# A change to a kernel

A Trainium2 kernel in Tile. Each change is traced through the code before it is run; then its result is given, and at the end why.

## The inputs

From the reference program:

~~~python
D_MODEL = 1024
BATCH = 1
SEQ = 1024
DEPTH = 1
DEC_BATCH = 8
DEC_SEQ = 8
PAST_LEN = 1024
PAGE_SIZE = 128
HEAD_DIM = 64
N_HEADS = D_MODEL // HEAD_DIM
N_KV_HEADS = 4
GQA_GROUP = N_HEADS // N_KV_HEADS
ATTN_W = N_HEADS * HEAD_DIM
KV_W = N_KV_HEADS * HEAD_DIM
WINDOW = 128
BLOCK = 128
CHUNK = 128
GMLP_CH = 128
GMLP_GROUPS = 6
GMLP_W = GMLP_GROUPS * GMLP_CH
D_FF = 2816
CONV_W = 3
EPS = 1e-5
NEG = -1e30
IN_SIZES = (ATTN_W, KV_W, KV_W, GMLP_W, GMLP_W, D_MODEL, D_MODEL)
IN_COLS = ATTN_W + 2 * KV_W + 2 * GMLP_W + 2 * D_MODEL
kernel_name = 'hybrid_swa_sink_gmlp_convffn_step'
_drawn_inputs = setup_inputs
def setup_inputs(seed: int = 0) -> dict:
    key = jax.random.key(seed)
    ks = jax.random.split(key, 24)
    f32 = jnp.float32
    def nrm(k, shape, scale):
        return jax.random.normal(k, shape, f32) * scale
    win_buf = min(WINDOW, PAST_LEN)
    return {
        'x_prompt': nrm(ks[0], (BATCH, SEQ, D_MODEL), 1.0),
        'x_sample': nrm(ks[1], (DEC_BATCH, DEC_SEQ, D_MODEL), 1.0),
        'cache_win_k': nrm(ks[2], (DEPTH, DEC_BATCH, win_buf, N_KV_HEADS, HEAD_DIM), 1.0),
        'cache_win_v': nrm(ks[3], (DEPTH, DEC_BATCH, win_buf, N_KV_HEADS, HEAD_DIM), 1.0),
        'state_conv': nrm(ks[4], (DEPTH, DEC_BATCH, CONV_W - 1, 2 * D_FF), 1.0),
        'norm_mix': 1.0 + nrm(ks[5], (DEPTH, D_MODEL), 0.02),
        'w_in': nrm(ks[6], (DEPTH, D_MODEL, IN_COLS), D_MODEL ** -0.5),
        'sinks': nrm(ks[7], (DEPTH, N_HEADS), 1.0),
        'gmlp_ln_g': 1.0 + nrm(ks[8], (DEPTH, GMLP_W), 0.02),
        'gmlp_ln_b': nrm(ks[9], (DEPTH, GMLP_W), 0.02),
        'gmlp_ws': nrm(ks[10], (DEPTH, GMLP_GROUPS, CHUNK, CHUNK), CHUNK ** -0.5),
        'gmlp_bs': 1.0 + nrm(ks[11], (DEPTH, GMLP_GROUPS, CHUNK), 0.05),
        'w_branch_attn': nrm(ks[12], (DEPTH, ATTN_W, D_MODEL), ATTN_W ** -0.5),
        'w_branch_gmlp': nrm(ks[13], (DEPTH, GMLP_W, D_MODEL), GMLP_W ** -0.5),
        'w_out': nrm(ks[14], (DEPTH, D_MODEL, D_MODEL), D_MODEL ** -0.5),
        'norm_ffn': 1.0 + nrm(ks[15], (DEPTH, D_MODEL), 0.02),
        'w_up': nrm(ks[16], (DEPTH, D_MODEL, 2 * D_FF), D_MODEL ** -0.5),
        'conv_w': nrm(ks[17], (DEPTH, CONV_W, 2 * D_FF), CONV_W ** -0.5),
        'conv_b': nrm(ks[18], (DEPTH, 2 * D_FF), 0.02),
        'w_down': nrm(ks[19], (DEPTH, D_FF, D_MODEL), D_FF ** -0.5),
        'norm_final': 1.0 + nrm(ks[20], (D_MODEL,), 0.02),
    }
def setup_inputs(seed=0):
    import zlib
    import numpy as np
    out = dict(_drawn_inputs(seed))
    spreads = {}
    factors = {'sinks': 24.316,
     'gmlp_ln_g': 24.417,
     'gmlp_ln_b': 24.312,
     'gmlp_bs': 3.139,
     'norm_ffn': 2.866,
     'conv_b': 3.838,
     'norm_final': 25.734}
    for name, (base, spread) in spreads.items():
        noise = np.random.default_rng([zlib.crc32(name.encode()), seed]).standard_normal(out[name].shape)
        drawn = base * np.exp(spread * noise) if base else spread * noise
        out[name] = __import__('jax').numpy.asarray(drawn.astype(out[name].dtype))
    for name, factor in factors.items():
        out[name] = (out[name] * factor).astype(out[name].dtype)
    return out
~~~

## The kernel

This version passes the check below. Parts that the changes do not touch are left out, as marked.

~~~python
from contextlib import ExitStack
import concourse.bass as bass
import concourse.tile as tile
from concourse import mybir
F32 = mybir.dt.float32
F32R = mybir.dt.float32r
I32 = mybir.dt.int32
AF = mybir.ActivationFunctionType
ALU = mybir.AluOpType
AX = mybir.AxisListType
PSUM = bass.MemoryType.PSUM
DRAM = bass.MemoryType.DRAM
P = 128
D = 1024
KD = 8
NS = 64
NPR = 1024
T = NS + NPR
HT = T // 2
NKV = 4
NH = 16
NG = 6
GW = 768
# ... lines 24 to 28 left out
def layer(tc, a):
    nc = tc.nc
    V, S, G, PE = nc.vector, nc.scalar, nc.gpsimd, nc.tensor
    def split(hi, lo, src, pin=False):
        for x in (S.copy(hi, src), V.tensor_sub(lo, src, hi.bitcast(F32))):
            if pin:
                tc.keep_in_program_order(x)
    def scale_split(hi, lo, src, by):
        S.activation(hi, src, AF.Copy, scale=by)
        V.scalar_tensor_tensor(lo, src, by, hi.bitcast(F32), ALU.mult, ALU.subtract)
    with ExitStack() as top:
        dram = top.enter_context(tc.tile_pool(name="dram", bufs=1, space=DRAM))
        x1d = [dram.tile([P, T], F32, name=f"x1d_{c}") for c in range(KD)]
        zd = [[dram.tile([P, 594], F32, name=f"zd_{f}_{e}") for e in range(2)] for f in range(FEW)]
        td = [dram.tile([P, 7, HT], F32, name=f"td_{i}") for i in range(NFF // 2)]
        cst = top.enter_context(tc.tile_pool(name="cst", bufs=1))
# ... lines 45 to 51 left out
        S.copy(warm, eps)
        gains = cst.tile([P, 3, KD], F32, name="c_gains")
        nc.scalar.dma_start(gains, a["gains"])
        ones = cst.tile([P, P], F32, name="c_ones")
        V.memset(ones, 1.0)
        ident = cst.tile([P, P], F32, name="c_ident")
        class Weights:
            def __init__(self, pool, raws, slots):
                self.pool, self.raws = pool, raws
                self.rings, self.n_slot, self.left = [(pool, slots)], 0, None
# ... lines 62 to 68 stand in the diff
            def add_pair(self, a_, b_, spread=False):
                if spread:
                    self.in_place.add(len(self.items))
                self.units += [(len(self.items), j) for j in (SPREAD if spread else range(7))]
                self.items.append(((a_, b_), KD, None))
            def add_own(self, load, src):
                self.units.append((len(self.items), "own"))
                self.items.append(((load,), 4, src))
            def add_pre(self, src, k):
                self.units.append((len(self.items), "pre"))
                self.items.append(((None,), k, src))
            def slot(self, pairs=False):
                rings = self.rings if pairs else self.rings[:1]
                at = self.n_slot % sum(n for _, n in rings) if pairs else 0
# ... lines 83 to 87 left out
            def half(self, pairs):
                if self.left is None or self.left[0] != pairs:
# ... lines 90 to 92 left out
                _, h, l = self.left
# ... lines 94 to 103 left out
            def load(self, upto):
                while self.loaded < min(upto, len(self.items)):
                    srcs, k, _ = self.items[self.loaded]
                    ts = []
                    if srcs[0] is None:
                        srcs = ()
                    elif callable(srcs[0]):
                        ts.append(srcs[0]())
                        srcs = ()
                    for src in srcs:
                        t = self.pool.tile([P, KD, P], F32, name="wraw", bufs=self.raws)
                        self.last = nc.sync.dma_start(t[:, 0:k, :], src[:, 0:k, :])
                        ts.append(t)
                    self.raw[self.loaded] = ts
                    self.loaded += 1
            def start(self, places):
                for i, place in enumerate(places):
                    self.raw[i] = [self.pool.tile([P, KD, P], F32, name="wraw", bufs=self.raws)]
                self.loaded = self.emitted = self.used = len(places)
                self.first = places
            def load_part(self, i, lo, hi):
                self.last = nc.sync.dma_start(self.raw[i][0][:, lo:hi], self.items[i][0][0][:, lo:hi])
            def split_part(self, i, lo, hi):
                h, l = self.first[i]
                split(h[:, lo:hi], l[:, lo:hi], self.raw[i][0][:, lo:hi])
                if hi == KD:
                    self.raw.pop(i)
            def total(self, name):
                if name not in self.sums:
                    ta, tb = self.raw[self.units[self.emitted][0]]
# ... lines 134 to 136 left out
                    if name in ("s2", "s4") and self.units[self.emitted][0] in self.in_place:
                        t = x
                    else:
                        t = self.sm.tile([P, 4, P], F32, name="ws", bufs=2)
# ... lines 141 to 143 left out
            def emit(self, upto):
                while self.emitted < min(upto, len(self.units)):
                    i, j = self.units[self.emitted]
                    _, k, dest = self.items[i]
                    if j not in ("own", "pre") and dest and not dest[0]():
                        break
                    self.load(i + 1)
                    t = self.raw[i][0] if j != "pre" else None
                    if j == "pre":
                        h, l = self.slot() if k > 4 else self.half(True)
                        for e, to in enumerate((h, l)):
                            self.last = nc.sync.dma_start(to[:, 0:k].bitcast(F32), dest[:, e])
                    elif j == "own":
                        h, l = self.half(False)
                        split(h, l, dest(t))
# ... lines 159 to 164 stand in the diff
                        split(h[:, 0:k], l[:, 0:k], t[:, 0:k, :])
                    else:
                        h, l = self.half(j != "half")
                        src = t[:, 0:k, :]
                        if j != "half":
                            tb = self.raw[i][1]
                            src = (lambda: t[:, 0:4], lambda: self.total("s1"),
                                   lambda: self.total("s2"), lambda: self.total("s4"),
                                   lambda: self.total("s3"), lambda: t[:, 4:8],
                                   lambda: tb[:, 4:8])[j]()
                        split(h, l, src)
                    self.made[self.emitted] = (h, l)
                    self.emitted += 1
                    if self.emitted == len(self.units) or self.units[self.emitted][0] != i:
                        self.raw.pop(i)
                        self.sums = {}
            def get(self, ahead=1, loads=3):
# ... lines 182 to 189 left out
                return self.made.pop(u)
        def mm3(ps, chunks, w, hs, k0, k1, nk):
            wh, wl = w
            for k in range(k0, k1):
                ah, al = hs[k]
                for i, (u, v) in enumerate(((wh, ah), (wh, al), (wl, ah))):
                    for lo, c0, c1 in chunks:
                        PE.matmul(ps[:, lo:lo + c1 - c0], u[:, k, :], v[:, c0:c1],
                                  start=(k == 0 and i == 0), stop=(k == nk - 1 and i == 2))
        W = Weights(top.enter_context(tc.tile_pool(name="wp", bufs=2)), 4, 4)
        W.sm = top.enter_context(tc.tile_pool(name="sm", bufs=2))
# ... lines 201 to 203 left out
        def right(stack, name, bufs=1):
            return stack.enter_context(tc.tile_pool(name=name, bufs=bufs, side="right", reuse_waits="tile"))
        def combine(t4, b11, b12, b21, b22, eng=G):
            eng.tensor_sub(t4[:, 0], b11, b12)
            eng.tensor_sub(t4[:, 2], b22, b12)
            V.scalar_tensor_tensor(t4[:, 1], t4[:, 2], -1.0, b11, ALU.mult, ALU.subtract)
            V.scalar_tensor_tensor(t4[:, 3], t4[:, 1], -1.0, b21, ALU.mult, ALU.subtract)
        def wt(i):
            return a["wt"][i].rearrange("p (k c) -> p k c", c=P)
        class Chain:
            def __init__(self, g, tx, ps, keeps, places, spread=False):
                self.g, self.n2, self.tx = g, (288, 256)[g], tx[g]
                self.ps, self.keeps, self.places, self.spread = ps, keeps, places, spread
                self.bank, self.kept = {}, {}
            def keep(self, name, src, by=1.0):
# ... lines 219 to 221 left out
                else:
                    S.activation(t, src, AF.Copy, scale=by)
                self.kept[name] = t
            def put(self, e, half, op, x, y):
                for to, lo, hi in self.places(e, half):
                    op(to, pick(x, to, lo, hi), pick(y, to, lo, hi))
            def product(self, j, w):
# ... lines 229 to 231 left out
                first = name not in self.bank
                if first:
                    self.bank[name] = self.ps.tile([P, 512], F32, name="st")[:, :self.n2]
                ps = self.bank[name]
                wh, wl = w
                for kk in range(4):
                    th, tl = (x[:, (0, 1, 2, 6, 3, 5, 4)[j]] for x in self.tx[kk])
                    for i, (u, v) in enumerate(((wh, th), (wh, tl), (wl, th))):
                        PE.matmul(ps, u[:, kk, :], v, start=first and kk + i == 0,
                                  stop=kk == 3 and i == 2, skip_group_check=True)
# ... lines 242 to 246 left out
                elif j == 2:
                    self.keep("u", ps)
                    if self.spread:
                        G.tensor_sub(kept["n"], kept["n"], kept["u"])
                        self.put(1, 1, G.tensor_sub, kept["n"], kept["5"])
                elif j == 3:
                    self.put(0, 1, V.tensor_add, kept["u"], ps)
                elif j == 4:
                    self.keep("n", ps, -1.0)
                    if not self.spread:
                        self.put(1, 1, G.tensor_sub, kept["n"], kept["5"])
                elif j == 5:
                    self.put(0, 0, V.tensor_add, kept["1"], ps)
                elif self.spread:
                    for to, lo, hi in self.places(1, 0):
                        V.scalar_tensor_tensor(to, pick(ps, to, lo, hi), -1.0, pick(kept["u"], to, lo, hi),
                                               ALU.mult, ALU.subtract)
                else:
                    for to, lo, hi in self.places(1, 0):
                        S.activation(to, pick(ps, to, lo, hi), AF.Copy, scale=-1.0)
# ... lines 267 to 269 left out
        groups = [dict(g=0, n=576, off=0, soff=NS, base=192, mbase=448, blk0=0,
                       chunks=[(192, 0, 320), (512, 320, 576)],
                       toks=[("s", 0), *((i, NS + P * i) for i in range(4))]),
                  dict(g=1, n=512, off=576, soff=0, base=0, mbase=0, blk0=4,
                       chunks=[(0, 0, 512)], toks=[(4 + i, P * i) for i in range(4)])]
# ... lines 275 to 278 left out
        vsd = dr("vsd", [NS, 256])
        qsd = dr("qsd", [P, KD, NS])
# ... lines 281 to 283 left out
        vd = [dr(f"vd{i}", [P, NKV, P]) for i in range(7)]
        v3d = dr("v3d", [P, 256])
        dvd = [None, *(dr(f"dvd{i}", [P, NKV, P]) for i in range(1, 8))]
        gvd = {name: dr(f"gvd{name}", [P, GW]) for gr in groups for name, _ in gr["toks"]}
        vnd = [dr(f"vnd{gr['g']}", [P, NG, len(gr["toks"]), P]) for gr in groups]
        t1d = [dr(f"t1d{kk}", [P, 7, 256]) for kk in range(4)]
        sd_ = [[dr(f"sd{g}{c}", [P, n]) for c in range(NG)] for g, n in ((0, 576), (1, 512))]
        msd = [dr(f"msd{c}", [P, 576]) for c in range(KD)]
        upd = [[dr(f"upd{f}_{j}", [P, 2, 4, P]) for j in range(7)] for f in range(NPRE)]
# ... lines 293 to 298 left out
        with ExitStack() as ph1:
            c1 = ph1.enter_context(tc.tile_pool(name="c1", bufs=1))
# ... lines 301 to 305 left out
            def stage(n):
                return stg.tile([P, 576], F32, name="stg")[:, :n]
            late = {}
            def load_late():
# ... lines 310 to 316 left out
                w2 = c1.tile([NS, NG, NS], F32, name="c_wss")
                w2r = stg.tile([P, 576], F32, name="stg")[:NS, :NG * NS]
                nc.sync.dma_start(w2r, a["wss"])
                m2 = stg.tile([P, 576], F32, name="stg")[:NS, :NG * NS].bitcast(I32)
# ... lines 321 to 325 left out
            wide = {}
            def dest256(key, half):
                def ready():
                    return "pool" in wide and (key[1] == 0 or "again" in wide)
                def go():
                    if half == 0:
                        wide[key] = tuple(wide["pool"].tile([P, KD, 256], F32R, name=x, bufs=2)
                                          for x in ("w2h", "w2l"))
                    h, l = wide[key]
# ... lines 335 to 337 left out
            for key in (("gv", 0, 0), ("gv", 0, 1), ("v", 0), ("gv", 0, 2), ("gv", 1, 0), ("gv", 1, 1)):
                for i in range(2):
                    W.add(wt(V0 + i if key[0] == "v" else GV0 + 2 * key[2] + i), KD, dest256(key, i))
            for (kind, c, d), gs in seq:
                W.add_pair(wt(a_tiles[kind][0] + c), wt(a_tiles[kind][1] + d), len(gs) == 1)
            for c in range(8):
                W.add(a["wpb"][c].rearrange("p (k c) -> p k c", c=P), NG)
            for at in (PA0, PA0, WO0, WO0):
                for c in range(8):
                    W.add(wt(at + c), KD)
            order = [*range(FEW, 9), 0, *range(9, 15), 1, *range(15, NFF), 2]
            for f in range(NPRE):
                for j in SPREAD:
                    W.add_pre(upd[f][j], 4)
            early = set(range(NPRE, FEW))
            for f in [*range(NPRE, FEW), *order]:
                W.add_pair(wt(UP0 + f), wt(UP0 + NFF + f), f in early)
# ... lines 355 to 360 left out
            def dn_unit(j, i):
                wp_, wq = wt(DN0 + half_p[i]), wt(DN0 + half_q[i])
                def a22():
                    t = own_tile("a22", i)
                    W.last = nc.sync.dma_start(t, wq[:, 4:8])
# ... lines 366 to 369 left out
                def add(to, x, y):
                    tc.keep_in_program_order(V.tensor_add(to, x, y))
                    return to
                none = lambda: None
                return {5: (lambda: W.raw_part(wq[:, 0:4]), lambda t: t),
                        0: (lambda: W.raw_part(wp_), first),
# ... lines 376 to 378 left out
                        1: (lambda: W.raw_part(wp_[:, 4:8]), lambda t: add(t, t, own["a22", i])),
                        3: (lambda: W.raw_part(wq[:, 0:4]), lambda t: add(t, t, own["s2", i]))}[j]
            for j in DN_ORDER:
                for i in range(NFF // 2):
                    W.add_own(*dn_unit(j, i))
            rstg = [c1.tile([P, len(gr["toks"])], F32, name=f"rst{gr['g']}") for gr in groups]
            lnst = c1.tile([P, 9, 3, 6], F32, name="lnst")
            pso = ExitStack()
            psa = pso.enter_context(tc.tile_pool(name="psa", bufs=7, space=PSUM))
            def bank():
                return psa.tile([P, 512], F32, name="st")
# ... lines 390 to 397 stand in the diff
                acc, n, toks = rsg[g], groups[g]["n"], groups[g]["toks"]
                for lo, hi in ((0, 320), (320, n)) if g == 0 else ((0, n),):
                    ps = bank()
                    for i, (name, at) in enumerate(toks):
                        m = NS if name == "s" else P
                        if lo <= at < hi:
                            PE.matmul(ps[:, at - lo:at - lo + m], rstg[g][0:m, i:i + 1].to_broadcast([m, P]),
                                      ident[0:m, 0:m], start=True, stop=True)
                    S.copy(acc[:, lo:hi], ps[:, 0:hi - lo])
            pa0, hs0o, th0, xro = ExitStack(), ExitStack(), ExitStack(), ExitStack()
            gvp = pa0.enter_context(tc.tile_pool(name="gvp", bufs=4))
            hp1 = pa0.enter_context(tc.tile_pool(name="hs1", bufs=1))
            wide["pool"] = pa0.enter_context(tc.tile_pool(name="wide", bufs=2))
            hp0 = right(hs0o, "hs0")
            rsg = [pool.tile([P, gr["n"]], F32, name=f"rs{gr['g']}") for gr, pool in zip(groups, (c1, hp1))]
            hs = [[], []]
            def h_of(g, k, x):
                n = groups[g]["n"]
                hh, hl = ((hp0, hp1)[g].tile([P, n], F32R, name=f"h{y}{k}") for y in "hl")
                for s in (slice(0, 320), slice(320, n)) if k == g == 0 else (slice(0, n),):
                    scale_split(hh[:, s], hl[:, s], x[:, s], gains[:, 0, k:k + 1])
                hs[g].append((hh, hl))
            def mm_tok(ps, g, lo, w, k):
                (ah, al), (wh, wl) = hs[g][k], w
# ... lines 422 to 456 stand in the diff
                if key in (("v", 1), ("gv", 1, 2)):
                    wide[key] = wide[key[0], 0, *key[2:]]
# ... lines 459 to 471 stand in the diff
            for _ in range(9):
                PE.matmul(idle[:, 0:P], ones, ones, start=True, stop=True)
            xk = [hp0.tile([P, 576], F32, name=f"x{k}") for k in range(KD)]
            places = [dest256(("gv", 0, 0), i)[1]() for i in range(2)]
            W.start([p[2:] for p in places])
            toks0 = groups[0]["toks"]
            nc.sync.dma_start(xk[0][:, 0:320], a["xt"][0:P, 0:320])
            for x, parts in enumerate((((0, 0, 2), (1, 0, 2)), (), ((0, 2, 4), (1, 2, 4)),
                                       ((0, 4, KD),), ((1, 4, KD),), (), (), ())):
                for part in parts:
                    W.load_part(*part)
                if x:
                    dma = load_x(groups[0], x, xk[x])
                else:
                    nc.sync.dma_start(xk[0][:, 320:576], a["xt"][0:P, 320:576])
            ps5 = [bank()[:, :256] for _ in toks0]
            for k, x in enumerate(xk):
                for part in ([(0, 0, 2), (1, 0, 2)], [], [(0, 2, 4), (1, 2, 4)], [],
                             [(0, 4, KD), (1, 4, KD)], [], [], [])[k]:
                    W.split_part(*part)
                h_of(0, k, x)
                for kx in () if k == 0 else (0, 1) if k == 1 else (k,):
                    for i, (_, lo) in enumerate(toks0):
                        mm_tok(ps5[i], 0, lo, wide["gv", 0, 0], kx)
# ... lines 496 to 501 stand in the diff
            with tc.issue_after(dma.ins):
                load_late()
            def first_out():
                stats_tok(0)
                for i in range(len(toks0)):
                    gv_out(0, i, 0, ps5[i])
            def x_job(k):
                def go():
                    x = stage(512)
# ... lines 511 to 519 left out
            tokens(0, ("gv", 0, 1), lambda i, ps: gv_out(0, i, 1, ps), jobs, first_out)
            tokens(0, ("v", 0), lambda i, ps: v_out(0, i, ps), jobs)
            stats_all(0)
            tokens(0, ("gv", 0, 2), lambda i, ps: gv_out(0, i, 2, ps), jobs)
# ... lines 524 to 533 left out
            def sums_of(g, kk):
                x_in(4 * g + kk + 1)
                n2, x = groups[g]["n"] // 2, xin.pop(4 * g + kk)
                for e in range(2):
                    k = kk + 4 * e
                    V.scalar_tensor_tensor(x[:, e], x[:, e], gains[:, 0, k:k + 1], rsg[g], ALU.mult, ALU.mult)
# ... lines 540 to 542 left out
            def t0_job(kk):
                def go():
                    first, t4, rest = sums_of(0, kk)
                    txa[0][kk] = th, tl = tuple(t0h.tile([P, 7, 288], F32R, name=f"t{y}{kk}") for y in "hl")
                    split(th[:, 0], tl[:, 0], first)
                    split(th[:, 1:5], tl[:, 1:5], t4)
                    split(th[:, 5:7], tl[:, 5:7], rest)
# ... lines 550 to 561 left out
            wide["again"] = True
            W.emit(W.used + 2)
            for p3 in (2, 0, 1):
                tokens(1, ("gv", 1, p3), lambda i, ps: gv_out(1, i, p3, ps), jobs)
# ... lines 566 to 575 left out
            def t1_load(i):
                if i < len(t1_list):
                    kk, lo, hi = t1_list[i]
                    x = t1_raw[i] = stage(512).rearrange("p (h c) -> p h c", h=2)[:, :hi - lo]
                    nc.sync.dma_start(x, t1d[kk][:, lo:hi])
            def t1_split(i):
                def go():
                    kk, lo, hi = t1_list[i]
                    th, tl = (t[:, lo:hi] for t in txa[1][kk])
                    x = t1_raw.pop(i)
                    tc.keep_in_program_order(S.copy(th, x))
                    V.tensor_sub(tl, x, th.bitcast(F32))
                    t1_load(i + 3)
                return go
            t1_all = [t1_split(i) for i in range(len(t1_list))]
            jobs = [lambda: [t1_load(i) for i in range(3)], none, none] + [
                lambda i=i: [go() for go in t1_all[i:i + 2]] for i in (0, 2)] + t1_all[4:]
            lno = ExitStack()
            def ln_scale(g):
                n = len(groups[g]["toks"])
# ... lines 596 to 602 stand in the diff
            def ln_job(g, i):
                def go():
                    if "lnp" not in late:
                        lnp = late["lnp"] = poola("ln", 1, lno)
                        for x in ("lng", "lnb"):
                            late[x] = lnp.tile([P, GW], F32, name=x)
# ... lines 609 to 621 stand in the diff
                    S.activation(v, v, AF.Identity, bias=late["mr"][:, 5 * g + i:5 * g + i + 1],
                                 scale=late["sd"][:, 5 * g + i:5 * g + i + 1])
                    V.tensor_mul(v, v, late["lng"])
                    V.tensor_add(v, v, late["lnb"])
                    nc.sync.dma_start(vnd[g][:, :, i], v.rearrange("p (g c) -> p g c", c=P))
                    if name == "s":
                        nc.sync.dma_start(a["gvs"], v[0:NS])
                return go
            lns = [ln_job(gr["g"], i) for gr in groups for i in range(len(gr["toks"]))]
            def mix_first():
                lno.close()
                mp = late["mp"] = poola("mix", 1, mxo)
                for x in ("wst", "bsb"):
                    late[x] = mp.tile([P, NG, P], F32, name=x)
                    nc.sync.dma_start(late[x], a[x])
                G.affine_select(late["wst"], late["wst"], [[0, NG], [1, P]], ALU.is_ge, 0.0, base=0,
                                channel_multiplier=-1)
            def mix_samples():
                mp = late["mp"]
                late["sm"] = mp.tile([P, NG, NS], F32, name="sm")
                ps = psa.tile([P, 512], F32, name="mx", bufs=1)
                for c in range(NG):
                    if c % 3 == 0:
                        v = stage(3 * P)[:NS].rearrange("p (c k) -> p c k", c=3)
                        nc.sync.dma_start(v, vnd[0][0:NS, c:c + 3, 0])
                    PE.matmul(ps[:, NS * c:NS * c + NS], v[:, c % 3], late["wss"][:, c, :], start=True, stop=True)
                V.tensor_add(late["sm"].rearrange("p c (b t) -> p c b t", t=8),
                             ps[:, 0:NG * NS].rearrange("p (c b t) -> p c b t", c=NG, t=8),
                             late["bsb"][:, :, None, 0:8].to_broadcast([P, NG, 8, 8]))
            mixin = {}
            def mix_load(i):
                if i < 2 * NG:
# ... lines 654 to 656 left out
                    nc.sync.dma_start(vn, vnd[g][:, c, 1 - g:5 - g])
                    gu = stage(n)
                    nc.sync.dma_start(gu, gud[c][:, gr["off"]:gr["off"] + n])
                    mixin[i] = vn, gu
            def mix_job(g, c):
                def go():
# ... lines 663 to 665 left out
                    vn, gu = mixin.pop(NG * g + c)
                    t, bsc = stage(n), late["bsb"][:, c:c + 1, :]
                    if has_s:
                        V.tensor_mul(t[:, 0:NS], late["sm"][:, c], gu[:, 0:NS])
                    ps = psa.tile([P, 512], F32, name="mx", bufs=1)
                    for i in range(4):
                        PE.matmul(ps[:, P * i:P * i + P], vn[:, i], late["wst"][:, c, :],
# ... lines 673 to 680 left out
            def a_finish(pair, g, zs):
                kind, c, d = pair
                off, n = groups[g]["off"], groups[g]["n"]
                for e, (x, z) in enumerate(zip((c, d), zs)):
                    if kind == "q":
                        S.activation(z, z, AF.Copy, scale=0.125)
# ... lines 687 to 692 left out
                        if g == 0:
                            nc.sync.dma_start(qsd[:, x], z[:, 0:NS])
                        continue
                    if kind == "k":
                        q = late["qk"].tile([P, 2, 576], F32R, name="q", bufs=2)[:, :, :n]
                        split(q[:, 0], q[:, 1], z)
                        nc.sync.dma_start(kd[x][:, :, off:off + n], q.bitcast(F32))
                        if g == 0:
                            nc.sync.dma_start(a["ksn"][:, x], z[:, 0:NS])
# ... lines 702 to 704 left out
                    if kind == "gu":
                        S.activation(z, z, AF.Gelu_apprx_tanh)
                    elif kind == "g":
                        S.activation(z, z, AF.Sigmoid)
                    to = {"gu": gud, "g": sgd[e]}[kind][x]
                    nc.sync.dma_start(to[:, off:off + n], z)
# ... lines 711 to 713 left out
            def load_s(g, c):
                if c < NG:
                    s_raw[c] = stage(groups[g]["n"])
                    nc.sync.dma_start(s_raw[c], sd_[g][c])
            def split_s(g, pool, c, pin=False):
                x = pool.tile([P, 2, groups[g]["n"]], F32R, name=f"s{g}{c}")
                split(x[:, 0], x[:, 1], s_raw.pop(c), pin)
                ss[g].append((x[:, 0], x[:, 1]))
            def prepare_samples():
# ... lines 723 to 725 left out
                def samples():
                    smp["qs"] = qs = sq.tile([P, 2, 8, 2, 4, 8], F32, name="qs")
                    smp["kn"] = sq.tile([P, 2, NS], F32, name="kn")
                    smp["vs"] = sq.tile([NS, 2 * P], F32, name="vs")
                    smp["m"] = sp.tile([P, P + 4 * NS], I32, name="msamp")
                    G.memset(qs, 0.0)
                    f = stage(KD * NS).rearrange("p (c t) -> p c t", t=NS)
                    for to, src in ((f, qsd), (smp["kn"], a["ksn"]), (smp["vs"], vsd), (smp["m"], a["msamp"])):
                        nc.sync.dma_start(to, src)
                    for c in range(KD):
                        kv = c // 2
                        r = 64 * (kv % 2)
                        for par in range(2):
                            G.tensor_copy(qs[r:r + 64, kv // 2, :, kv % 2, 2 * (c % 2) + par, :],
                                          f[64 * par:64 * par + 64, c].rearrange("p (b t) -> p b t", t=8))
                def cache(name, src, i):
                    def go():
                        t = sp.tile([P, 8, P], F32, name="cache", bufs=3)
                        nc.sync.dma_start(t, a[src][i])
                        smp[name].append(t)
# ... lines 746 to 758 left out
            def operands(gr, kv):
                def go():
                    if kv == NKV:
# ... lines 762 to 765 left out
                    at, nk = ((NS, 512), (448, 640))[g]
# ... lines 767 to 775 left out
            def prepare(gr):
# ... lines 777 to 780 left out
                gr["vst"], gr["dvst"] = {}, {}
                def value(name, src, i):
                    def go():
                        t = gr[name][i] = vp.tile([P, NKV, P], F32R, name=f"{name}{i}")
# ... lines 785 to 787 left out
                return [operands(gr, 0)] * (1 - g) + [value("vst", vd, vs[0])] + [
                    x for i in range(len(ds)) for x in (
                        [value("vst", vd, vs[i])] * (i > 0) + [value("dvst", dvd, ds[i])])] + [operands(gr, 1)]
            done, prep, qko = [], [], ExitStack()
            late["qk"] = poola("qk", 1, qko)
            for at, (pair, gs) in enumerate(seq):
# ... lines 794 to 805 left out
                for j in range(7):
                    w = W.get(3, 1 if j < 4 else 4 if at == len(seq) - 1 else 2)
                    for ch in chains:
                        ch.product(j, w)
                    if done:
                        done.pop(0)()
# ... lines 812 to 821 left out
            psp = ph1.enter_context(tc.tile_pool(name="psp", bufs=1, space=PSUM, reuse_waits="tile"))
# ... lines 823 to 827 left out
            actp.append(bo[0].enter_context(tc.tile_pool(name="act0", bufs=1, reuse_waits="tile")))
# ... lines 829 to 856 left out
                            V.tensor_mul(t, t, st["ps"][:, base:base + n])
# ... lines 858 to 883 left out
            def attention(gr, pieces):
                g, n, off, soff = gr["g"], gr["n"], gr["off"], gr["soff"]
                has_s = soff > 0
                act, kst, vst, dvst, qt = actp[g], *(gr[x] for x in ("kst", "vst", "dvst", "qt"))
# ... lines 888 to 899 left out
                if has_s:
# ... lines 901 to 935 left out
                    def tr_s(kc):
                        s2 = st[kc]
                        pt, pn = psp.tile([P, 512], F32, name="pt"), psp.tile([P, 512], F32, name="po")
# ... lines 939 to 946 left out
                    def pv_s(kc):
                        pts, vc = st[kc], smp["vc"][kc]
                        po = psp.tile([P, 512], F32, name="po")
                        PE.matmul(po, vs[:, kc * P:kc * P + P], pts[0:NS, 512:1024], start=True, stop=False,
                                  skip_group_check=True)
                        for b in range(8):
                            s = slice(64 * b, 64 * b + 64)
                            PE.matmul(po[:, s], vc[:, b, :], pts[:, s], start=False, stop=b == 7,
                                      skip_group_check=True)
# ... lines 956 to 977 left out
                with tc.tile_pool(name=f"at{g}", bufs=1) as ap:
# ... lines 979 to 1014 left out
                    def tr_p(kv, i):
                        s = st.pop((kv, i))
                        pt = psp.tile([P, 512], F32, name="pt")
# ... lines 1018 to 1229 left out
        def t_upto(loads, splits):
            for n in range(len(ts["raw"]), min(loads, 7 * (NFF // 2))):
                j, i = DN_ORDER[n // (NFF // 2)], n % (NFF // 2)
                raw = dnp["t"].tile([P, HT], F32, name="traw", bufs=4)
# ... lines 1234 to 1240 left out
        def pool2(name, bufs, **kw):
            return ph2.enter_context(tc.tile_pool(name=name, bufs=bufs, reuse_waits="tile", **kw))
# ... lines 1243 to 1397 left out
        with ExitStack() as ph3:
            def pool3(name, bufs, **kw):
                return ph3.enter_context(tc.tile_pool(name=name, bufs=bufs, reuse_waits="tile", **kw))
            NU = NFF // 2
            x1, acc = {}, []
# ... lines 1403 to 1423 left out
            def square(dh, th, m, e, first=False, add=True):
                lo, hi = spans[e]
                x, to = x1[dh, th][:, m, lo:hi], acc[th][:, lo:hi]
# ... lines 1427 to 1476 left out
            psd = ph3.enter_context(tc.tile_pool(name="psd", bufs=6, space=PSUM, reuse_waits="tile"))
            psl = ph3.enter_context(tc.tile_pool(name="psl", bufs=2, space=PSUM, reuse_waits="tile"))
            bank = [psd.tile([P, 512], F32, name="dn") for _ in range(6)]
# ... lines 1480 to 1501 left out
            for at, j in enumerate(DN_ORDER):
# ... lines 1503 to 1506 left out
                for lo, hi in blocks:
                    if at == 0:
                        if lo in (2, 5):
                            later.pop(0)()
                        if lo == 8:
# ... lines 1512 to 1516 left out
                            acc += [lp.tile([P, HT], F32, name=f"acc{th}") for th in range(2)]
# ... lines 1518 to 1556 left out
def layout(np, x_prompt, x_sample, cache_win_k, cache_win_v, state_conv, norm_mix, w_in, sinks,
# ... lines 1558 to 1583 left out
    ins["lng"] = np.tile(gmlp_ln_g[0][None], (P, 1))
    ins["lnb"] = np.tile(gmlp_ln_b[0][None], (P, 1))
# ... lines 1586 to 1626 left out
~~~

## The check

Each version is built for the chip and then run in the instruction-level simulator with its race detector on. The run must end, and the outputs must be finite and agree with the reference within bounds. A version can fail by a data race, a semaphore race, a deadlock, NaN or inf, wrong values, a read of memory that it has not written, or a refusal by the build. The simulator fills memory that was never written with NaN and refuses most reads of bytes that still belong to an earlier tile. Tile gives a tile its slot at its first write; tiles of one tag take their slots in the order in which the code first writes them, while other ready work may be reordered; a deadlock over slots is found when the kernel is built.

## Change 1, to the kernel above

~~~diff
--- before.py
+++ after.py
@@ -62,7 +62,7 @@
                 self.items, self.units, self.more = [], [], None
                 self.raw, self.made, self.sums = {}, {}, {}
                 self.loaded = self.emitted = self.used = 0
-                self.sm, self.in_place = None, set()
+                self.sm, self.in_place, self.seen = None, set(), []
             def add(self, src, k, dest=None):
                 self.units.append((len(self.items), "dest" if dest else "full" if k > 4 else "half"))
                 self.items.append(((src,), k, dest))
@@ -159,6 +159,7 @@
                     elif j == "dest":
                         h, l, hd, ld = dest[1]()
                         split(hd, ld, t[:, 0:k, :])
+                        self.seen.append(t)
                     elif j == "full":
                         self.left = None
                         h, l = self.slot()
@@ -390,8 +391,9 @@
             def stats_tok(g):
                 acc = rsg[g]
                 pt = bank()[:, :len(groups[g]["toks"])]
-                for i, (_, lo) in enumerate(groups[g]["toks"]):
-                    PE.matmul(pt[:, i:i + 1], acc[:, lo:lo + P], ones[:, 0:1], start=True, stop=True)
+                for i, (name, lo) in enumerate(groups[g]["toks"]):
+                    for r, m in ((0, NS), (64, NS)) if name == "s" else ((0, P),):
+                        PE.matmul(pt[r:r + m, i:i + 1], acc[:, lo:lo + m], ones[:, 0:1], start=True, stop=True)
                 S.activation(rstg[g], pt, AF.Sqrt, bias=eps, scale=1.0 / D)
                 V.reciprocal(rstg[g], rstg[g])
             def stats_all(g):
@@ -422,35 +424,49 @@
                 for i, (u, v) in enumerate(((ah, wh), (ah, wl), (al, wh))):
                     PE.matmul(ps, u[:, lo:lo + P], v[:, k, :], start=k + i == 0,
                               stop=k == KD - 1 and i == 2)
+            hsf = hp0.tile([P, KD, NS], F32, name="hsf")
+            def samples_tile(key, between):
+                ps, raw = bank()[:, :P], [W.seen.pop(0) for _ in range(2)]
+                for k in range(KD):
+                    for e in range(2):
+                        PE.matmul(ps[64 * e:64 * e + 64], hsf[:, k], raw[e][:, k], start=k == 0, stop=k == KD - 1,
+                                  skip_group_check=True)
+                if between:
+                    between()
+                v = gvp.tile([P, 256], F32, name="gv")[:, 0:P]
+                S.activation(v, ps, AF.Copy if key[0] == "v" else AF.Gelu_apprx_tanh, scale=rstg[0][:, 0:1])
+                for e in range(2):
+                    x = v[64 * e:64 * e + 64]
+                    if key[0] == "v":
+                        nc.sync.dma_start(vsd[:, P * e:P * e + P], x)
+                        nc.sync.dma_start(a["vsn"].rearrange("b t c -> (b t) c")[:, P * e:P * e + P], x)
+                    else:
+                        c = 256 * key[2] + P * e
+                        nc.sync.dma_start(gvd["s"][0:NS, c:c + P], x)
             def v_out(g, i, ps):
                 name = groups[g]["toks"][i][0]
                 v = gvp.tile([P, 256], F32, name="gv")
                 S.activation(v, ps, AF.Copy, scale=rstg[g][:, i:i + 1])
-                if name == "s":
-                    nc.sync.dma_start(vsd, v[0:NS])
-                    for b in range(8):
-                        nc.sync.dma_start(a["vsn"][b], v[8 * b:8 * b + 8])
-                else:
-                    if name == 4:
-                        late["v"] = gvp.tile([P, 256], F32, name="gv")
-                        nc.sync.dma_start(late["v"], v3d)
-                    for to, x in ((vd, v), (dvd, None)):
-                        if x is None and name:
-                            x = gvp.tile([P, 256], F32, name="gv")
-                            V.tensor_sub(x, v, late["v"])
-                        if x is not None and name < len(to):
-                            t = gvp.tile([P, NKV, P], F32R, name="vst", bufs=2)
-                            split(t[:, :, 0:64], t[:, :, 64:128], x.rearrange("p (h d) -> p h d", d=64))
-                            nc.sync.dma_start(to[name], t.bitcast(F32))
-                    late["v"] = v
-                    if name == 3:
-                        nc.sync.dma_start(v3d, v)
+                if name == 4:
+                    late["v"] = gvp.tile([P, 256], F32, name="gv")
+                    nc.sync.dma_start(late["v"], v3d)
+                for to, x in ((vd, v), (dvd, None)):
+                    if x is None and name:
+                        x = gvp.tile([P, 256], F32, name="gv")
+                        V.tensor_sub(x, v, late["v"])
+                    if x is not None and name < len(to):
+                        t = gvp.tile([P, NKV, P], F32R, name="vst", bufs=2)
+                        split(t[:, :, 0:64], t[:, :, 64:128], x.rearrange("p (h d) -> p h d", d=64))
+                        nc.sync.dma_start(to[name], t.bitcast(F32))
+                late["v"] = v
+                if name == 3:
+                    nc.sync.dma_start(v3d, v)
                 if name == 7:
                     nc.sync.dma_start(a["vp"], v)
             def gv_out(g, i, p3, ps):
                 v = gvp.tile([P, 256], F32, name="gv")
                 S.activation(v, ps, AF.Gelu_apprx_tanh, scale=rstg[g][:, i:i + 1])
-                if g == 0:
+                if g == 0 and i:
                     V.bn_stats(lnst[:, i, p3], v)
                 nc.sync.dma_start(gvd[groups[g]["toks"][i][0]][:, 256 * p3:256 * p3 + 256], v)
             def tokens(g, key, out, jobs, between=None):
@@ -459,13 +475,16 @@
                 else:
                     W.get()
                     W.get()
-                for i, (_, lo) in enumerate(groups[g]["toks"]):
-                    ps = bank()[:, :256]
-                    for k in range(KD):
-                        mm_tok(ps, g, lo, wide[key], k)
-                    if between and i == 0:
-                        between()
-                    out(i, ps)
+                for i, (name, lo) in enumerate(groups[g]["toks"]):
+                    if name == "s":
+                        samples_tile(key, between)
+                    else:
+                        ps = bank()[:, :256]
+                        for k in range(KD):
+                            mm_tok(ps, g, lo, wide[key], k)
+                        if between and i == 0:
+                            between()
+                        out(i, ps)
                     if jobs:
                         jobs.pop(0)()
             idle = bank()
@@ -496,6 +515,7 @@
             W.load(5)
             W.emit(4)
             for k, x in enumerate(xk):
+                G.tensor_scalar(hsf[:, k], x[:, 0:NS], gains[:, 0, k:k + 1], None, ALU.mult)
                 S.activation(x, x, AF.Square)
                 if k:
                     V.tensor_add(rsg[0], xk[0] if k == 1 else rsg[0], x)
@@ -596,7 +616,7 @@
                 mv = late["lnp"].tile([P, 5, 2], F32, name="mv", bufs=2)[:, 0:n]
                 sd, mr = (late[x][:, 5 * g:5 * g + n] for x in ("sd", "mr"))
                 for t in range(n):
-                    V.bn_aggr(mv[:, t], lnst[:, 5 * g + t, 0:3 - g])
+                    V.bn_aggr(mv[:, t], lnst[:, 5 * g + t, 0:2 if g or t == 0 else 3])
                 S.activation(sd, mv[:, :, 1], AF.Sqrt, bias=eps)
                 V.reciprocal(sd, sd)
                 V.scalar_tensor_tensor(mr, mv[:, :, 0], -1.0, sd, ALU.mult, ALU.mult)
@@ -609,13 +629,13 @@
                             nc.sync.dma_start(late[x], a[x])
                         for x in ("sd", "mr"):
                             late[x] = lnp.tile([P, 9], F32, name=x)
+                    for t, name in ((0, "s"),) * (g == i == 0) + ((5 + i, 4 + i),) * (g == 0 and i < 4):
+                        for e in range(2):
+                            x = stage(384)
+                            nc.sync.dma_start(x, gvd[name][:, 384 * e:384 * e + 384])
+                            V.bn_stats(lnst[:, t, e], x)
                     if i == 0:
                         ln_scale(g)
-                    if g == 0 and i < 4:
-                        for e in range(2):
-                            x = stage(384)
-                            nc.sync.dma_start(x, gvd[groups[1]["toks"][i][0]][:, 384 * e:384 * e + 384])
-                            V.bn_stats(lnst[:, 5 + i, e], x)
                     lnp, name = late["lnp"], groups[g]["toks"][i][0]
                     v = lnp.tile([P, GW], F32, name="v", bufs=2)
                     nc.sync.dma_start(v, gvd[name])
~~~

### Trace

1. Hunks in order.
 - `self.seen`: a new Python list.
 - The `"dest"` branch of `emit` appends the raw `wraw` tile to it.
 - `stats_tok`: the sample column `pt[:, 0]` is filled by two M=64 matmuls at partitions 0 and 64.
 - `hsf` [128, 8, 64] F32 in `hp0`, and `samples_tile`: one bank, fp32 matmuls, one `gv` slot, DMAs to `vsd`, `vsn` and `gvd["s"]`.
 - `v_out` loses its sample branch, and `gv_out` skips `bn_stats` for i=0.
 - `tokens` routes "s" to `samples_tile`.
 - A GpSimd `tensor_scalar` writes `hsf`.
 - `bn_aggr` takes two records for t=0.
 - `ln_job` computes the records of t=0 from `gvd["s"]`.

2. Do the popped raws match the key? Items 0 and 1 are `("gv",0,0)`. `W.start` sets `emitted = 2`, and these go through `split_part`, so they are never appended. `W.emit(4)` emits items 2 and 3, which gives `seen = [raw2, raw3]`, the two halves of `("gv",0,1)`. The `tokens` calls for group 0 come in the order `("gv",0,1)`, `("v",0)`, `("gv",0,2)`, which is items 2-3, 4-5, 6-7 and the order of the `W.add` loop. Each call pops two from the front. Items 8 to 11 are appended and never popped, which costs nothing. The pairing holds, provided the left-out `get` emits both halves before `samples_tile`; the normal path reads `wide[key]` at the same place and needs the same emissions.

3. Can the longer life of the raws lock the four `wraw` slots? Items 0 and 1 take slots 0 and 1, `W.load(5)` puts items 2, 3 and 4 in slots 2, 3 and 0, and item 5 takes slot 1. Item 6 needs slot 2, now held until the sample matmuls of `("gv",0,1)` finish. Those matmuls need `hsf`, raw2, raw3 and a bank, and none of these depends on item 6. Item 7 waits in the same way. Item 8 waits on the samples of `("v",0)`, which need items 4 and 5, already loaded. The load waits while the matmuls stay ready, so no cycle is visible. `get` is left out, so its exact look-ahead is not known.

4. Are the sample matmuls legal and right? `hsf[:, k]` is [128, 64] and `raw[e][:, k]` is [128, 128], both F32 in SBUF. The output `ps[64*e:64*e+64]` is [64, 128] at partition 0 or 64, each a legal column start. Each half has its own start flag at k=0. The Trainium skill's PSUM page says that a first matmul clears bits over the bank and only the quadrants written, so e=1 clears quadrants 2 and 3 and leaves e=0 alone, although both groups are open at once. On trip k=3 both add to their own halves, and k=7 closes both. The layout closes.

5. Is `hsf` written in time and with the right values? `G.tensor_scalar(hsf[:, k], x[:, 0:NS], gains[...], None, ALU.mult)` stands before the in-place `S.activation(x, x, AF.Square)`, so it reads unsquared x, and Tile orders the square behind it. All operands are SBUF, so GpSimd may take them. The value is x times gain, the same as `scale_split` makes. All eight k are written before `tokens`. The growth is 8*64*4 = 2048 bytes per partition in `hp0`; the whole sum cannot be formed from the printed lines.

6. Does the scale fit partitions 64 to 127? In `stats_tok`, r=0 and r=64 both use `acc[:, 0:64]`, so `rstg[0][:, 0]` holds the 64 sample values twice. `samples_tile` has half e=1 on partitions 64-127, where row 64+t is token t, so the scale is correct. `between()` runs before the activation, so `rstg` is written first. `stats_all` takes `rstg[g][0:NS, 0:1]` for "s", which is unaffected.

7. Are the banks enough? `ps5` holds five, `idle` one and `samples_tile` one. The `pt` bank takes the slot of `idle`, whose visible matmuls come earlier. The tag `st` has seven slots, the same count as the old path that allocated `ps` before `between`.

8. The value path: `vsd[:, P*e:P*e+P]` receives 64 rows by 128 columns for e=0 and 1, which covers [64, 256]. The `vsn` view merges b and t to 64 rows. Both outputs are whole. For the other tokens the dedented body of `v_out` is unchanged.

9. Who writes `gvd["s"]`, declared `[P, GW]` = [128, 768]? `first_out` calls `gv_out(0, 0, 0, ps5[0])`, which stores all 128 rows of columns 0:256. Columns 256:512 come from `("gv",0,1)` with c=256 and 384, and columns 512:768 from `("gv",0,2)` with c=512 and 640. Each of these goes to `gvd["s"][0:NS, c:c+P]`, which is rows 0 to 63. Previously `gv_out` stored all 128 rows for all three parts. Now rows 64 to 127 of columns 256:768 have no visible writer.

10. Does anything read those rows? In `ln_job(0, 0)`, `nc.sync.dma_start(x, gvd[name][:, 384 * e:384 * e + 384])` has name "s" and no row limit. With e=0 it takes columns 0:384, so rows 64-127 of 256:384 are unwritten; with e=1 all 384 columns are unwritten there. `stage(384)` gives all 128 partitions. `V.bn_stats(lnst[:, 0, e], x)` then runs on all 128 partitions and yields NaN on 64-127. `ln_scale(0)` carries it through `bn_aggr`, `Sqrt`, `reciprocal` and `mr`, in column 0. Later `nc.sync.dma_start(v, gvd[name])` reads the full rows again, and the Identity activation and both vector operations work on NaN.

11. Does the NaN reach an output? `gvs` takes `v[0:NS]`, `mix_samples` reads `vnd[0][0:NS, c:c+3, 0]`, and `mix_load` for g=0 reads `vnd[0][:, c, 1:5]`, which skips index 0. Partition lanes do not mix in the vector work, so no printed line carries the NaN to an output. It exists in intermediate tiles only, where the simulator still sees it as operands and results. Initialising lines for `gvd` could only be in left-out code; the earlier version needed none.

12. Are the records for the live rows right? For t=0 the two records cover 384+384 columns and `bn_aggr` takes `0:2`; t=1 to 4 take three of 256. Records 5 to 8 are still written by jobs i=0 to 3 of group 0, before `ln_scale(1)`. Record 0 is written before `ln_scale(0)`. This closes for rows 0 to 63.

13. Weighing: pairing, slots, flags, scale and statistics hold for live rows. The certain fault on every schedule is that `ln_job(0, 0)` loads the never-written rows 64-127 of `gvd["s"]`, and they arrive as NaN in `bn_stats`. The outputs would probably be finite, so the forecast rests on NaN on the way being refused. The same fault may be named a read of unwritten memory, but the NaN fill makes NaN in the intermediate tiles the likelier first report.

Verdict before the run: it produces NaN or inf (chance of passing: 13 in 100).

### Result

The version produced NaN or inf.

~~~text
NonfiniteError: gvds_157 has 8192 nan elements, 16.666666666666664%
~~~

## Trying a fix

Step 10 found it. On `gvds_157`, 8192 NaN elements are 64 rows by columns 256:384, one sixth of the 128 by 384 load with e=0. Steps 9 and 10 hold. `samples_tile` has to fill rows 64 to 127 too, which serves both full-row loads of `gvd["s"]`.

~~~diff
--- before.py
+++ after.py
@@ -443,5 +443,6 @@
                     else:
                         c = 256 * key[2] + P * e
-                        nc.sync.dma_start(gvd["s"][0:NS, c:c + P], x)
+                        for r in (0, NS):
+                            nc.sync.dma_start(gvd["s"][r:r + NS, c:c + P], x)
             def v_out(g, i, ps):
                 name = groups[g]["toks"][i][0]
~~~

Both row halves of each 128-column piece now receive finite values, and `gv_out` already fills columns 0:256, so all of `gvd["s"]` is written before `ln_job(0, 0)` loads it. The upper rows are filler that no printed output takes. Four stores are added and no tile. The remaining risk is a fault that the early stop hid, in the later statistics, in the attention of the samples or in a left-out line; it weighs less than the cured fault. Chance of passing: 88 in 100.

The patched version passed the check.

The pass confirms that the half-written tile was the fault, and that pairing, scale and statistics hold for this build and these inputs; the patched version was not run on a chip. It cures the read: rows 64 to 127 now get a copy of the sample rows. The live rows keep the values they had, at the price of four extra stores. The copies serve the full-row loads alone: no printed output depends on them. The other place is `ln_job` with `ln_scale`, where the work on token `"s"` alone would be limited to NS rows; the other tokens need all 128.

## Why change 1 failed

What decides the case is the check's NaN fill of memory that was never written, together with the rows that the code stores and loads. Under this check a load has to find every element it names written, whether or not a later line uses the result.

The passing kernel stored every row of all three parts through `gv_out`, and took the statistics of the samples from the live tile.

On a chip the printed readers use only `v[0:NS]`, `vnd[0][0:NS, ...]` and `vnd[0][:, c, 1:5]`, and the VectorE page says lanes do not mix, so only the checker objects; not run there.

The trace in hindsight. Steps 9 and 10 decided it, and both hold. Step 13 chose the right class, NaN rather than a read of unwritten memory. The tile named is the DRAM tile that the load reads, so the report came at the load, before `bn_stats` could work on what it brought, where steps 10 and 13 followed the NaN.

Steps 2 and 3 rested on the left-out `get`. The first run reached the simulator, which settles step 3's slot doubt for that build, and the patched version's pass bears out step 2's pairing. Step 11's claim that the outputs would stay finite was never run with the NaN in place. The trace named no second fault, and none showed.

To carry over. When a change narrows the rows stored to a DRAM scratch tile, compare every later load of that tile with the rows and columns still written, including lanes whose results nobody uses.
